# A change to a kernel

A Trainium2 kernel in Tile. Each change is traced through the code before it is run; then its result is given, and at the end why.

## The inputs

From the reference program:

~~~python
D_MODEL = 1024
BATCH = 1
SEQ = 1024
DEPTH = 2
GRID_W = 64
CTX_LEN = 256
MIX_WIDTH = D_MODEL
F_GROUPS = 4
F_CH = MIX_WIDTH // 2 // F_GROUPS
F_WIDTH = F_GROUPS * F_CH
H_DIFF = 4
DH = MIX_WIDTH // 2 // H_DIFF // 2
DV = 2 * DH
QK_WIDTH = H_DIFF * 2 * DH
ATT_WIDTH = H_DIFF * DV
F0 = 0
Q0 = F0 + F_WIDTH
K0 = Q0 + QK_WIDTH
V0 = K0 + QK_WIDTH
G0 = V0 + ATT_WIDTH
EVEN_IN = G0 + MIX_WIDTH
CONV_WIDTH = MIX_WIDTH
CONV_K = 3
ODD_IN = 4 * CONV_WIDTH
N_EVEN = (DEPTH + 1) // 2
N_ODD = DEPTH // 2
ROPE_BASE = 10000.0
Q_BLOCK = 128
EPS = 1e-6
ATTN_SCALE = DH ** -0.5
kernel_name = "hybrid_fourier_diffattn_shortconv_dit"
_drawn_inputs = setup_inputs
def setup_inputs(seed: int = 0) -> dict:
    key = jax.random.key(seed)
    ks = jax.random.split(key, 20)
    f32 = jnp.float32
    D = D_MODEL
    nrm = lambda k, shape, s: (jax.random.normal(k, shape, f32) * s)
    return {
        "x": nrm(ks[0], (BATCH, SEQ, D), 1.0),
        "c": nrm(ks[1], (BATCH, D), 1.0),
        "ctx": nrm(ks[2], (BATCH, CTX_LEN, D), 1.0),
        "c_ctx": nrm(ks[3], (D,), 1.0),
        "norm_g": 1.0 + nrm(ks[4], (DEPTH, D), 0.02),
        "ada_w": nrm(ks[5], (DEPTH, D, 3 * D), D ** -0.5),
        "ada_b": nrm(ks[6], (DEPTH, 3 * D), 0.01),
        "even_w_in": nrm(ks[7], (N_EVEN, D, EVEN_IN), D ** -0.5),
        "even_q_norm": 1.0 + nrm(ks[8], (N_EVEN, DH), 0.02),
        "even_k_norm": 1.0 + nrm(ks[9], (N_EVEN, DH), 0.02),
        "even_lambda_q1": nrm(ks[10], (N_EVEN, DH), 0.1),
        "even_lambda_k1": nrm(ks[11], (N_EVEN, DH), 0.1),
        "even_lambda_q2": nrm(ks[12], (N_EVEN, DH), 0.1),
        "even_lambda_k2": nrm(ks[13], (N_EVEN, DH), 0.1),
        "even_subln": 1.0 + nrm(ks[14], (N_EVEN, DV), 0.02),
        "even_w_out": nrm(ks[15], (N_EVEN, MIX_WIDTH, D), MIX_WIDTH ** -0.5),
        "odd_w_in": nrm(ks[16], (N_ODD, D, ODD_IN), D ** -0.5),
        "odd_conv_w": nrm(ks[17], (N_ODD, CONV_K, CONV_WIDTH), CONV_K ** -0.5),
        "odd_w_out": nrm(ks[18], (N_ODD, CONV_WIDTH, D), CONV_WIDTH ** -0.5),
    }
def setup_inputs(seed=0):
    import zlib
    import numpy as np
    out = dict(_drawn_inputs(seed))
    spreads = {}
    factors = {'even_q_norm': 8.0,
     'even_k_norm': 8.0,
     'even_lambda_q1': 8.0,
     'even_lambda_q2': 3.592,
     'even_subln': 7.583}
    for name, (base, spread) in spreads.items():
        noise = np.random.default_rng([zlib.crc32(name.encode()), seed]).standard_normal(out[name].shape)
        drawn = base * np.exp(spread * noise) if base else spread * noise
        out[name] = __import__('jax').numpy.asarray(drawn.astype(out[name].dtype))
    for name, factor in factors.items():
        out[name] = (out[name] * factor).astype(out[name].dtype)
    return out
~~~

## The kernel

This version passes the check below. Parts that the changes do not touch are left out, as marked.

~~~python
from contextlib import ExitStack
import numpy as np
import concourse.bass as bass
import concourse.tile as tile
from concourse import mybir
F32 = mybir.dt.float32
F32R = mybir.dt.float32r
AF = mybir.ActivationFunctionType
ALU = mybir.AluOpType
AX = mybir.AxisListType
PSUM = bass.MemoryType.PSUM
ENG = mybir.EngineType
MANUAL = {ENG.PE, ENG.DVE, ENG.Activation, ENG.Pool}
P = 128
D = 1024
T = 1024
TC = 256
KT = 8
NTC = TC // P
NK = NTC + T // P
NKEY = NK * P
NH = 4
EPS = 1e-6
LAM0 = 0.2
NB = 512
POOLK = 256
S_C, S_G, S_B, S_CW, S_SUB, S_QG, S_KG, S_L = 0, 16, 32, 80, 104, 105, 169, 233
S_N = 489
def block_kernel(tc, A):
# ... lines 30 to 32 left out
    def opn(name, side="left", space=None):
        kw = dict(name=name, bufs=1, side=side, reuse_waits="tile")
        if space is not None:
            kw["space"] = space
        cm = tc.tile_pool(**kw)
        pools[name] = (cm, cm.__enter__())
        return pools[name][1]
    def cls(*names):
        for n in names:
            pools.pop(n)[0].__exit__(None, None, None)
    f32 = lambda t: t.bitcast(F32)
    const = opn("const")
    wp = opn("w")
    hp = opn("h")
    pst = opn("pst", space=PSUM)
    acc = opn("acc", space=PSUM)
# ... lines 49 to 54 left out
    sel, ident = cst[:, 0:2], cst[:, 2:2 + P]
    ones = const.tile([P, P], F32, name="ones")
    nc.vector.memset(ones, 1.0)
    mhalf = const.tile([P, 8], F32, name="mhalf")
# ... lines 59 to 61 left out
    xs = [[None] * KT for _ in range(2)]
    def load_x(half):
        for k in range(KT):
            t = hp.tile([P, NB], F32, name="xt", tag="h", bufs=33)
            nc.sync.dma_start(out=t, in_=A["xT"][k, :, half * NB:(half + 1) * NB])
            xs[half][k] = t
    cs = const.tile([P, KT, 32], F32, name="cs")
# ... lines 69 to 71 left out
    shiftc = [const.tile([P, KT, 2], F32, name=f"shift{L}") for L in range(2)]
    sc = [const.tile([P, KT, 2], F32, name=f"sc{L}") for L in range(2)]
    gate = [const.tile([P, KT], F32, name=f"gate{L}") for L in range(2)]
    bias1 = const.tile([P, 2, KT], F32, name="bias1")
    nc.vector.tensor_scalar(
        out=bias1, in0=small[:, S_B:S_B + 48].rearrange("p (l k) -> p l k", l=2)[:, :, 8:16],
        scalar1=1.0, scalar2=None, op0=ALU.add)
    def ada_load(L, j):
        ts = []
        for q in range(2):
            t = adap.tile([P, 4, NB], F32, name="ada_raw", bufs=3)
            nc.sync.dma_start(out=t, in_=A["ada"][L, j, q])
            ts.append(t)
        return ts
    def ada_mul(L, j, ts=None):
        ts = ts or ada_load(L, j)
        ps = pst.tile([P, NB], F32, name="ps_ada", tag="t", bufs=2)
        for kk in range(2):
            for i in range(4):
                k = 2 * i + kk
                nc.tensor.matmul(ps[32 * i:32 * i + 32, :], lhsT=cs[:, k, :], rhs=ts[k // 4][:, k % 4, :],
                                 start=kk == 0, stop=kk == 1)
        ev = post.tile([P, NB], F32, name="ada_ev", tag="o", bufs=3)
        nc.scalar.copy(out=ev, in_=ps)
        return ev
    def ada_col(L, j, ev):
        ps2 = pst.tile([P, 8], F32, name="ps_col", tag="t", bufs=2)
# ... lines 99 to 102 left out
        if j < 4:
            ks = slice(2 * j, 2 * j + 2)
            nc.vector.tensor_tensor(
                out=shiftc[L][:, ks, :], in0=p3[:, 0:2, :],
                in1=small[:, bb + 2 * j:bb + 2 * j + 2].unsqueeze(2).broadcast_to([P, 2, 2]), op=ALU.add)
            nc.vector.tensor_tensor(
                out=sc[L][:, ks, :], in0=p3[:, 2:4, :],
                in1=bias1[:, L, ks].unsqueeze(2).broadcast_to([P, 2, 2]), op=ALU.add)
            nc.vector.tensor_tensor(
                out=sc[L][:, ks, :], in0=sc[L][:, ks, :],
                in1=small[:, S_G + 8 * L + 2 * j:S_G + 8 * L + 2 * j + 2].unsqueeze(2).broadcast_to([P, 2, 2]),
                op=ALU.mult)
        else:
            ks = slice(4 * (j - 4), 4 * (j - 4) + 4)
# ... lines 117 to 169 stand in the diff
        hi = pool.tile([P, n], F32R, name="hhi", tag=tag, bufs=bufs)
        nc.scalar.copy(out=hi, in_=x)
        lo = pool.tile([P, n], F32R, name="hlo", tag=tag, bufs=bufs)
        eng.tensor_tensor(out=lo, in0=x, in1=f32(hi), op=ALU.subtract)
        return hi, lo
    post = opn("post", "right")
    lw = post.tile([P, 2, 64], F32, name="lw", tag="sqk", bufs=1)
    l4 = small[:, S_L:S_L + 256].rearrange("p (v d) -> p v d", v=4)
    l2 = const.tile([P, 2], F32, name="l2")
    neglam = const.tile([P, 1], F32, name="neglam")
    nc.vector.tensor_mul(out=lw, in0=l4[:, 0:4:2, :], in1=l4[:, 1:4:2, :])
    nc.vector.tensor_reduce(out=l2, in_=lw, op=ALU.add, axis=AX.X)
    nc.scalar.activation(out=l2, in_=l2, func=AF.Exp)
    nc.vector.tensor_sub(out=neglam, in0=l2[:, 1:2], in1=l2[:, 0:1])
    nc.vector.tensor_scalar(out=neglam, in0=neglam, scalar1=-LAM0, scalar2=None, op0=ALU.add)
    g08 = const.tile([P, 1], F32, name="g08")
    nc.vector.tensor_scalar(out=g08, in0=small[:, S_SUB:S_SUB + 1], scalar1=1.0 - LAM0, scalar2=None, op0=ALU.mult)
    rope = wp.tile([P, 2, KT, 64], F32, name="rope", tag="wraw", bufs=2)
    nc.sync.dma_start(out=rope, in_=A["rope"])
    gains = post.tile([P, 2, 64], F32, name="gains")
    nc.vector.tensor_scalar(out=gains[:, 0, :], in0=small[:, S_QG:S_QG + 64], scalar1=0.125, scalar2=None,
                            op0=ALU.mult)
    nc.vector.tensor_copy(out=gains[:, 1, :], in_=small[:, S_KG:S_KG + 64])
    gt = {}
    for w in range(2):
        t1 = post.tile([P, KT, 64], F32, name=f"gt1_{w}")
        nc.gpsimd.tensor_tensor(out=t1, in0=rope[:, 0], in1=gains[:, w:w + 1, :].broadcast_to([P, KT, 64]),
                                op=ALU.mult)
        t2 = post.tile([P, KT, 64], F32, name=f"gt2_{w}")
# ... lines 199 to 201 left out
        for s in range(2):
            for c in range(2):
                nc.gpsimd.tensor_tensor(out=o4[:, :, c, s, :], in0=i4[:, :, c, s, :],
                                        in1=g4[:, c, 1 - s, :].unsqueeze(1).broadcast_to([P, KT, 16]), op=ALU.mult)
        gt[w] = (t1, t2)
    kd = tc.dram_tile((2, 2 * NH, P, NK, P), F32, name="kd")
    qd = tc.dram_tile((2 * NH, P, KT, P), F32, name="qd")
    vd = tc.dram_tile((NH, P, NK, P), F32, name="vd")
    def proj_step(ps, tt, c, k):
        if tt < NTC:
            hh, hl = (a[:, tt * P:(tt + 1) * P] for a in HC[k])
        else:
            half, o = divmod(tt - NTC, 4)
            hh, hl = (a[:, o * P:(o + 1) * P] for a in H[half][k])
        whi, wlo = (w[:, (k % 2) * NB:(k % 2 + 1) * NB] for w in W[(0, 4, 8, 20)[c] + k // 2])
        nc.tensor.matmul(ps, lhsT=hh, rhs=whi, start=k == 0, stop=False)
        nc.tensor.matmul(ps, lhsT=hh, rhs=wlo, start=False, stop=False)
        nc.tensor.matmul(ps, lhsT=hl, rhs=whi, start=False, stop=k == KT - 1)
    def proj_tok(tt, c):
        ps = acc.tile([P, NB], F32, name="ps_tok", tag="acc", bufs=6)
        for k in range(KT):
            proj_step(ps, tt, c, k)
        return ps
    def qk_a(ps, w, tt):
        sq = post.tile([P, NB], F32, name="sqk", bufs=1)
        nc.scalar.activation(out=sq, in_=ps, func=AF.Square)
        s8 = post.tile([P, 8], F32, name="s8", bufs=2)
        nc.vector.tensor_reduce(out=s8, in_=sq.rearrange("p (a d) -> p a d", d=64), op=ALU.add, axis=AX.X)
        nc.gpsimd.tensor_scalar(out=s8, in0=s8, scalar1=1.0 / 64, scalar2=EPS, op0=ALU.mult, op1=ALU.add)
        nc.gpsimd.tensor_tensor(out=s8, in0=s8, in1=mhalf, op=ALU.pow)
        kn = post.tile([P, NB], F32, name="kn", bufs=2)
        k3 = kn.rearrange("p (a d) -> p a d", d=64)
        nc.vector.tensor_tensor(out=k3, in0=ps.rearrange("p (a d) -> p a d", d=64),
                                in1=s8.unsqueeze(2).broadcast_to([P, 8, 64]), op=ALU.mult)
        ctx_ = w == 1 and tt < NTC
        if not ctx_:
            t = tt - NTC
            t1, t2 = gt[w]
            o = post.tile([P, NB], F32, name="ko", tag="o", bufs=3)
            o5 = o.rearrange("p (a c s j) -> p a c s j", a=8, c=2, s=2)
            k5 = kn.rearrange("p (a c s j) -> p a c s j", a=8, c=2, s=2)
            g2 = t2[:, t, :].rearrange("p (c s j) -> p c s j", c=2, s=2)
            for s in range(2):
                nc.vector.tensor_tensor(out=o5[:, :, :, s, :], in0=k5[:, :, :, 1 - s, :],
                                        in1=g2[:, :, s, :].unsqueeze(1).broadcast_to([P, 8, 2, 16]), op=ALU.mult)
            nc.vector.tensor_tensor(out=k3, in0=k3, in1=t1[:, t:t + 1, :].broadcast_to([P, 8, 64]), op=ALU.mult)
        ods = []
        for b in range(2):
            od = post.tile([P, 4, 2, 64], F32, name="od", bufs=4)
            kb = k3[:, 4 * b:4 * b + 4, :]
            if ctx_:
                nc.vector.tensor_tensor(out=od[:, :, 0, :], in0=kb, op=ALU.mult,
                                        in1=gains[:, 1:2, :].broadcast_to([P, 4, 64]))
# ... lines 255 to 257 left out
            nc.scalar.copy(out=od[:, :, 1, :], in_=od[:, :, 0, :])
            ods.append(od)
        return ods, w, tt
    def qk_b(ods, w, tt):
        for b, od in enumerate(ods):
            pt = pst.tile([P, NB], F32, name="ps_t", tag="t", bufs=2)
            for a in range(4):
                nc.tensor.transpose(pt[:, a * P:(a + 1) * P], od[:, a].rearrange("p r d -> p (r d)"), ident)
            th = post.tile([P, NB], F32R, name="th", tag="th", bufs=2)
            nc.scalar.copy(out=th, in_=pt)
            ab = slice(4 * b, 4 * b + 4)
            v = lambda t: t.rearrange("p (a d) -> p a d", a=4)
            if w == 1:
                tl = post.tile([P, NB], F32R, name="tl", tag="tl", bufs=2)
                nc.vector.tensor_sub(out=tl, in0=pt, in1=f32(th))
                nc.sync.dma_start(out=kd[0, ab, :, tt, :].rearrange("a p d -> p a d"), in_=v(f32(th)))
                nc.sync.dma_start(out=kd[1, ab, :, tt, :].rearrange("a p d -> p a d"), in_=v(f32(tl)))
            else:
                nc.vector.tensor_sub(out=th[64:128, :], in0=pt[64:128, :], in1=f32(th[64:128, :]))
# ... lines 277 to 306 stand in the diff
    first = list(range(6))
    accs = [acc.tile([P, NB], F32, name="ps_tok", tag="acc", bufs=6) for _ in first]
    fins = []
    def mod0(j):
        for k in (2 * j, 2 * j + 1):
            HC[k] = modulated(xc[k], TC, 0, k, 1, hcp, "hc", 17)
        for k in (2 * j, 2 * j + 1):
            H[0][k] = modulated(xs[0][k], NB, 0, k, 0, hp, "h", 33)
    def steps(j, tiles):
# ... lines 316 to 343 stand in the diff
    for k in range(KT):
        H[1][k] = modulated(xs[1][k], NB, 0, k, 0, hp, "h", 33, nc.vector if k % 2 else nc.gpsimd)
    adas = [(0, 4), (0, 5)] + [(1, j) for j in range(6)]
    evs = []
    alds = [ada_load(*adas[0])]
    def ada_some():
        if evs:
            ada_col(*evs.pop())
        if adas:
            L, j = adas.pop(0)
# ... lines 354 to 361 stand in the diff
    for tt in range(len(first), NK):
        fins.append(qk_a(proj_tok(tt, 0), 1, tt))
        qk_b(*fins.pop(0))
    wnext(2)
# ... lines 366 to 371 stand in the diff
        nc.sync.dma_start(out=vd[:, :, tt, :].rearrange("h p d -> p h d"),
# ... lines 373 to 389 stand in the diff
        ps = acc.tile([P, NB], F32, name="ps_feat", tag="acc", bufs=6)
        whi, wlo = w
        for k in range(KT):
            a, b = whi[:, k * P:(k + 1) * P], wlo[:, k * P:(k + 1) * P]
            nc.tensor.matmul(ps, lhsT=a, rhs=rhs[half][k][0], start=k == 0, stop=False)
            nc.tensor.matmul(ps, lhsT=a, rhs=rhs[half][k][1], start=False, stop=False)
            nc.tensor.matmul(ps, lhsT=b, rhs=rhs[half][k][0], start=False, stop=k == KT - 1)
        return ps
    def gate_tile(f, pool, bufs=2):
        w = W[12 + f]
        for half in range(2):
            ps = proj_feat(w, H, half)
            s = pool.tile([P, NB], F32, name="sg_o", tag="o", bufs=bufs)
            nc.scalar.activation(out=s, in_=ps, func=AF.Silu)
            nc.sync.dma_start(out=sgd[f, :, half * NB:(half + 1) * NB], in_=s)
            if fins:
                qk_b(*fins.pop(0))
            if evs:
                ada_some()
    gate_tile(0, post, 3)
    cls("post", "hc", "ada")
    fod = tc.dram_tile((4, P, T), F32, name="fod")
    ftab = opn("ftab", "right")
    tabs = ftab.tile([P, 4, 4, NB], F32R, name="tabs")
    for i in range(4):
        nc.gpsimd.dma_start(out=tabs[:, i], in_=A["dft"][i])
    ftx = ftab.tile([P, NB + 2], F32R, name="ftx")
    nc.gpsimd.dma_start(out=ftx, in_=A["dftx"])
    zodd, alt = ftx[:, 0:NB], ftx[:, NB:NB + 2]
    cht = ftab.tile([P, 4, P], F32R, name="cht")
    nc.gpsimd.dma_start(out=cht, in_=A["dftc"])
    ge = opn("ge", "right")
    for f in range(1, KT):
        wnext()
        gate_tile(f, ge)
    wnext(4)
    EO = [ftab.tile([P, 4, NB], F32R, name=f"eo{i}") for i in range(4)]
    for n in range(4):
        psa = proj_tok(NTC + n, 3)
        a = ge.tile([P, NB], F32, name="fa", bufs=2)
        nc.scalar.copy(out=a, in_=psa)
        psb = proj_tok(NTC + n + 4, 3)
        for i, op in enumerate((ALU.add, ALU.subtract)):
            e = ge.tile([P, NB], F32, name=f"fe{i}", bufs=1)
            nc.vector.tensor_tensor(out=e, in0=a, in1=psb, op=op)
            nc.scalar.copy(out=EO[2 * i][:, n, :], in_=e)
# ... lines 436 to 442 stand in the diff
        hi = pool.tile([P, n], F32R, name=name + "h", bufs=bufs)
        nc.scalar.copy(out=hi, in_=src)
        lo = pool.tile([P, n], F32R, name=name + "l", bufs=bufs)
        nc.vector.tensor_sub(out=lo, in0=src, in1=f32(hi))
        return hi, lo
    def fft_a(g):
        cs_ = slice(g * P, (g + 1) * P)
        sg = fev.tile([P, T], F32, name="sgf", bufs=1)
        nc.sync.dma_start(out=sg, in_=sgd[g])
        pc = acc.tile([P, NB], F32, name="ps_gc", tag="acc", bufs=6)
        ps = acc.tile([P, NB], F32, name="ps_gs", tag="acc", bufs=6)
        p5 = pst.tile([P, 8], F32, name="ps_g5", tag="t", bufs=2)
        for i, (pp, th, tl) in enumerate(((pc, 0, 1), (ps, 2, 3))):
            for n in range(4):
                xh, xl = EO[2 * i][:, n, cs_], EO[2 * i + 1][:, n, cs_]
                nc.tensor.matmul(pp, lhsT=xh, rhs=tabs[:, th, n], start=n == 0, stop=False)
                nc.tensor.matmul(pp, lhsT=xh, rhs=tabs[:, tl, n], start=False, stop=False)
                nc.tensor.matmul(pp, lhsT=xl, rhs=tabs[:, th, n], start=False, stop=i == 1 and n == 3)
# ... lines 461 to 463 left out
            if i == 0:
                nc.tensor.matmul(pp, lhsT=EO[2][:, 0, cs_], rhs=zodd, start=False, stop=False)
                nc.tensor.matmul(pp, lhsT=EO[3][:, 0, cs_], rhs=zodd, start=False, stop=True)
        ch, cl = split(fev, pc, NB, "gc", 2)
        sh, sl = split(fev, ps, NB, "gs", 2)
        dh, dl = split(fev, p5[:, 0:2], 2, "g5", 2)
        return g, sg, ch, cl, sh, sl, dh, dl
    def fft_b(g, sg, ch, cl, sh, sl, dh, dl):
        pe = acc.tile([P, NB], F32, name="ps_fe", tag="acc", bufs=6)
        po = acc.tile([P, NB], F32, name="ps_fo", tag="acc", bufs=6)
        p6 = pst.tile([P, 8], F32, name="ps_f5", tag="t", bufs=2)
        for pp, a, b, i, n in ((pe, ch, cl, 0, NB), (po, sh, sl, 2, NB), (p6, dh, dl, 0, 2)):
            nc.tensor.matmul(pp[:, :n], lhsT=cht[:, i], rhs=a, start=True, stop=False)
            nc.tensor.matmul(pp[:, :n], lhsT=cht[:, i + 1], rhs=a, start=False, stop=False)
            nc.tensor.matmul(pp[:, :n], lhsT=cht[:, i], rhs=b, start=False, stop=True)
        e = fev.tile([P, NB], F32, name="fee", bufs=1)
        nc.scalar.copy(out=e, in_=pe)
        fo = fev.tile([P, T], F32, name="fo", bufs=2)
        nc.vector.tensor_sub(out=fo[:, 0:NB], in0=e, in1=po)
        nc.vector.tensor_add(out=fo[:, NB:T], in0=e, in1=po)
        nc.vector.tensor_copy(out=fo[:, NB:NB + 1], in_=p6[:, 0:1])
        nc.vector.tensor_mul(out=fo, in0=fo, in1=sg)
        nc.sync.dma_start(out=fod[g], in_=fo)
    prev = None
    for g in range(5):
        cur = fft_a(g) if g < 4 else None
        if prev is not None:
            fft_b(*prev)
        prev = cur
    man.__exit__(None, None, None)
# ... lines 494 to 499 stand in the diff
    S = [sco.tile([P, 3 * NB], F32, name=f"S{m}") for m in range(2)]
    NG = 2 * NH
    NQ = 4 * NG
    preps, tiles, z0s, groups = {}, {}, {}, {}
    def att_prep(h):
        v = ap_.tile([P, NKEY], F32, name="v", bufs=2)
        ks, qs = [], []
        for m in range(2):
            a = 2 * h + m
            qq = ap_.tile([P, T], F32R, name="qq", bufs=4)
            nc.gpsimd.dma_start(out=qq, in_=qd[a].rearrange("p t d -> p (t d)"))
            kk = [ap_.tile([P, NKEY], F32R, name=n, bufs=4) for n in ("kh", "kl")]
            for i in range(2):
                nc.gpsimd.dma_start(out=kk[i], in_=kd[i, a].rearrange("p t d -> p (t d)"))
            ks.append(kk)
            qs.append(qq)
        nc.sync.dma_start(out=v, in_=vd[h].rearrange("p t d -> p (t d)"))
        preps[h] = (ks, qs, v)
    def score(i, m):
        ks, qs, _ = preps[i // 8]
        q = qs[m][:, (i % 8) * P:(i % 8 + 1) * P]
        for c0, cn in CH:
            kc = slice(c0, c0 + cn)
            nc.tensor.matmul(S[m][:, kc], lhsT=q, rhs=ks[m][0][:, kc], start=True, stop=False)
            nc.tensor.matmul(S[m][:, kc], lhsT=q, rhs=ks[m][1][:, kc], start=False, stop=True)
    def rowmax(i, m):
        nm = av.tile([P, 1], F32, name=f"nm{m}", bufs=2)
# ... lines 527 to 533 stand in the diff
            z = z0s[i // 4][:, i % 4:i % 4 + 1]
        else:
            z = av.tile([P, 1], F32, name="z1", bufs=2)
        nc.scalar.activation(out=p, in_=S[m][:, :NKEY], func=AF.Exp, bias=tiles.pop((i, m, "nm")), accum_out=z)
        tiles[i, m] = (p, z)
    def combine(i):
        p0, z0 = tiles[i, 0]
        p1, z1 = tiles.pop((i, 1))
        c = av.tile([P, 1], F32, name="cc", bufs=2)
        nc.vector.reciprocal(out=c, in_=z1)
        nc.vector.scalar_tensor_tensor(out=c, in0=c, scalar=neglam, in1=z0, op0=ALU.mult, op1=ALU.mult)
        ks = slice(NKEY - POOLK, NKEY)
        if POOLK:
            nc.gpsimd.tensor_tensor(out=p1[:, ks], in0=p1[:, ks], in1=c.broadcast_to([P, POOLK]), op=ALU.mult)
            nc.gpsimd.tensor_tensor(out=p0[:, ks], in0=p0[:, ks], in1=p1[:, ks], op=ALU.add)
        ks = slice(0, NKEY - POOLK)
# ... lines 550 to 556 stand in the diff
        nc.scalar.copy(out=at, in_=pt)
        groups[g, k] = at
    def unit_a(g, k):
        if k == 0:
            groups[g] = pst.tile([P, NB], F32, name="ps_av", tag="t", bufs=2)
        v = preps[g // 2][2]
        nc.tensor.matmul(groups[g], lhsT=v[:, k * P:(k + 1) * P], rhs=groups.pop((g, k)),
                         start=k == 0, stop=k == NK - 1)
    def units(g, what):
        if 0 <= g < NG:
            for w in what.split():
                (unit_t if w[0] == "t" else unit_a)(g, int(w[1:]))
    def fin_a(g):
        f, half = NH + g // 2, g % 2
# ... lines 571 to 579 stand in the diff
        nc.gpsimd.tensor_scalar(out=zz, in0=zz, scalar1=EPS, scalar2=None, op0=ALU.mult)
        groups[g, "f"] = [sg, o, sq, zz]
    def fin_b(g):
        sg, o, sq, zz = groups[g, "f"]
        ps = pst.tile([P, 8], F32, name="ps_ss", tag="t", bufs=2)[:, 0:4]
        for t in range(4):
            nc.tensor.matmul(ps[:, t:t + 1], lhsT=sq[:, t * P:(t + 1) * P], rhs=ones_dv, start=True, stop=True)
        nc.vector.tensor_tensor(out=zz, in0=ps, in1=zz, op=ALU.add)
        nc.gpsimd.tensor_tensor(out=zz, in0=zz, in1=mhalf[:, 0:4], op=ALU.pow)
        dg = av.tile([P, NB], F32, name="odg", bufs=2)
        nc.gpsimd.tensor_tensor(out=dg.rearrange("p (t q) -> p t q", t=4),
                                in0=ident.unsqueeze(1).broadcast_to([P, 4, P]),
                                in1=zz.unsqueeze(2).broadcast_to([P, 4, P]), op=ALU.mult)
        groups[g, "f"].append(dg)
    def fin_c(g):
        dg = groups[g, "f"][4]
        psr = pst.tile([P, NB], F32, name="ps_r", tag="t", bufs=2)
        nc.tensor.matmul(psr, lhsT=ones, rhs=dg, start=True, stop=True)
        groups[g, "f"].append(psr)
    def fin_d(g):
        f, half = NH + g // 2, g % 2
        sg, o, _, _, _, psr = groups.pop((g, "f"))
        nc.vector.scalar_tensor_tensor(out=o, in0=o, scalar=g08, in1=psr, op0=ALU.mult, op1=ALU.mult)
        nc.gpsimd.tensor_tensor(out=o, in0=o, in1=sg, op=ALU.mult)
        yh = yao.tile([P, NB], F32R, name="yh", tag="y", bufs=16)
        nc.scalar.copy(out=yh, in_=o)
        yl = yao.tile([P, NB], F32R, name="yl", tag="y", bufs=16)
        nc.gpsimd.tensor_tensor(out=yl, in0=o, in1=f32(yh), op=ALU.subtract)
# ... lines 608 to 616 stand in the diff
                att_prep(i // 8 + 1)
            if r == 1 and 0 <= g - 2 < NG:
                fin_b(g - 2)
            if on:
                score(i, 0)
            if 0 < i <= NQ:
                expo(i - 1, 1)
            units(g - 1 if r else g - 2, U1[r])
            if r == 0 and 0 <= g - 2 < NG:
                fin_a(g - 2)
            if on:
                rowmax(i, 0)
            if 0 < i <= NQ:
                combine(i - 1)
            if on:
                expo(i, 0)
# ... lines 633 to 702 stand in the diff
            elif i == 1:
                nc.vector.tensor_mul(out=u[:, hs], in0=u[:, hs], in1=ps)
            elif i == 2:
                nc.scalar.activation(out=s[:, hs], in_=ps, func=AF.Silu)
            else:
                nc.vector.tensor_mul(out=b[:, hs], in0=s[:, hs], in1=ps)
        v = cp.tile([P, T], F32, name="v", bufs=1)
        cw = [small[:, S_CW + 3 * ct + i:S_CW + 3 * ct + i + 1] for i in range(3)]
        nc.vector.tensor_scalar(out=v, in0=u, scalar1=cw[1], scalar2=None, op0=ALU.mult)
        for i, pairs in ((0, ((1, 0, 512), (513, 514, 510), (1023, 512, 1))),
                         (2, ((0, 1, 512), (514, 513, 510), (512, 1023, 1)))):
            for d, q, n in pairs:
                nc.vector.scalar_tensor_tensor(out=v[:, d:d + n], in0=u[:, q:q + n], scalar=cw[i],
                                               in1=v[:, d:d + n], op0=ALU.mult, op1=ALU.add)
        for half in range(2):
            nc.vector.tensor_mul(out=v[:, hsl[half]], in0=v[:, hsl[half]], in1=b[:, hsl[half]])
            yh = y1p.tile([P, NB], F32R, name="yh", tag="y", bufs=32)
            nc.scalar.copy(out=yh, in_=v[:, hsl[half]])
            yl = y1p.tile([P, NB], F32R, name="yl", tag="y", bufs=32)
# ... lines 722 to 737 stand in the diff
    b = a.view(np.uint32)
    r = (b + 0x7FF + ((b >> 12) & 1)) & np.uint32(0xFFFFF000)
    return r.astype(np.uint32).view(np.float32)
def _split(a):
    h = _hi(a)
    return h, _hi((a - h).astype(np.float32))
def _constants():
    f = np.float32
    sel = np.zeros((P, 2), f)
    for i in range(4):
# ... lines 748 to 758 left out
    C, S = np.cos(ang), np.sin(ang)
    C[0] = (np.arange(512) % 2 == 0)
    t = []
    for a in (C, S):
        for q in _split(a):
            t.append(q.reshape(4, P, 512).transpose(1, 0, 2))
# ... lines 765 to 773 left out
def _layout(i):
    x = {k: np.asarray(v) for k, v in i.items()}
    d = {}
    d["xT"] = x["x"][0][_PERM].T.reshape(8, P, T)
    d["ctxT"] = x["ctx"][0].T.reshape(8, P, TC)
    col = lambda v: v.reshape(-1, P).T
    rep = lambda v: np.broadcast_to(v.reshape(1, -1), (P, v.size))
    cc = np.stack([x["c"][0], x["c_ctx"]], 1).reshape(8, P, 2).transpose(1, 0, 2).reshape(P, 16)
    cw = x["odd_conv_w"][0].T.reshape(8, P, 3).transpose(1, 0, 2).reshape(P, 24)
# ... lines 783 to 792 left out
    d["wtok"] = np.stack([wi[:, c:c + 512].reshape(4, 2, P, 512).transpose(0, 2, 1, 3).reshape(4, P, 1024)
# ... lines 794 to 801 left out
def kernel(**inputs):
# ... lines 803 to 805 left out
    arrays, A = {}, {}
    for name, a in _layout(inputs).items():
        arrays[f"in_{name}_dram"] = a
        A[name] = nc.dram_tensor(f"in_{name}_dram", a.shape, mybir.dt.from_np(a.dtype), kind="ExternalInput").ap()
    A["out"] = nc.dram_tensor("out_0_dram", (KT, P, T), F32, kind="ExternalOutput").ap()
# ... lines 811 to 817 left out
~~~

## The check

Each version is built for the chip and then run in the instruction-level simulator with its race detector on. The run must end, and the outputs must be finite and agree with the reference within bounds. A version can fail by a data race, a semaphore race, a deadlock, NaN or inf, wrong values, a read of memory that it has not written, or a refusal by the build. The simulator fills memory that was never written with NaN and refuses most reads of bytes that still belong to an earlier tile. Tile gives a tile its slot at its first write; tiles of one tag take their slots in the order in which the code first writes them, while other ready work may be reordered; a deadlock over slots is found when the kernel is built.

## Change 1, to the kernel above

~~~diff
--- before.py
+++ after.py
@@ -117,53 +117,52 @@
             nc.vector.tensor_tensor(
                 out=gate[L][:, ks], in0=p3[:, :, 0],
                 in1=small[:, bb + 16 + 4 * (j - 4):bb + 16 + 4 * (j - 4) + 4], op=ALU.add)
-    wpools = [[wp, 6, 2]]
-    wq, wdone = [], []
-    def wraw(src, n=P * KT):
-        pool, nhi, nraw = wpools[0]
-        wpools.append(wpools.pop(0))
-        raw = pool.tile([P, n], F32, name="wraw", bufs=nraw)
-        nc.sync.dma_start(out=raw, in_=src)
-        wq.append((raw, pool, nhi, n))
-    def wsplit(eng=nc.gpsimd):
-        raw, pool, nhi, n = wq.pop(0)
-        hi = pool.tile([P, n], F32R, name="whi", bufs=nhi)
-        nc.scalar.copy(out=hi, in_=raw)
-        lo = pool.tile([P, n], F32R, name="wlo", bufs=nhi)
-        eng.tensor_tensor(out=lo, in0=raw, in1=f32(hi), op=ALU.subtract)
-        return hi, lo
-    def wload(src, eng=nc.gpsimd):
-        wraw(src)
-        return wsplit(eng)
-    def rms_bcast(pool, acc_sq, n, width, name):
+    wpools = [[wp, 6]]
+    wq, W, wsrc = [], [], []
+    def wraw():
+        if wsrc:
+            raw = wp.tile([P, P * KT], F32, name="wraw", bufs=2)
+            nc.sync.dma_start(out=raw, in_=wsrc.pop(0))
+            wq.append(raw)
+    def wnext(n=1, eng=nc.gpsimd):
+        for _ in range(n):
+            if not wq:
+                return
+            raw = wq.pop(0)
+            pool, nhi = wpools[0]
+            wpools.append(wpools.pop(0))
+            hi = pool.tile([P, P * KT], F32R, name="whi", bufs=nhi)
+            nc.scalar.copy(out=hi, in_=raw)
+            lo = pool.tile([P, P * KT], F32R, name="wlo", bufs=nhi)
+            eng.tensor_tensor(out=lo, in0=raw, in1=f32(hi), op=ALU.subtract)
+            W.append((hi, lo))
+            wraw()
+    def rms_sum(tiles, n, pool):
+        ps = pst.tile([P, 8], F32, name="ps_ss", tag="t", bufs=2)
+        for k, t in enumerate(tiles):
+            sq = pool.tile([P, NB], F32, name="sq", tag="o", bufs=3)
+            nc.scalar.activation(out=sq[:, :n], in_=t, func=AF.Square)
+            for i in range(n // P):
+                nc.tensor.matmul(ps[:, i:i + 1], lhsT=sq[:, i * P:(i + 1) * P], rhs=ones[:, 0:1],
+                                 start=k == 0, stop=k == len(tiles) - 1)
+        return ps
+    def rms_diag(ps, n, pool, tag):
         nt = n // P
-        ps = pst.tile([P, 8], F32, name="ps_ss", tag="t", bufs=2)
-        for t in range(nt):
-            nc.tensor.matmul(ps[:, t:t + 1], lhsT=acc_sq[:, t * P:(t + 1) * P], rhs=ones[:, 0:1],
-                             start=True, stop=True)
-        rs = pool.tile([P, 8], F32, name="rs", bufs=2)
-        nc.vector.tensor_scalar(out=rs[:, :nt], in0=ps[:, :nt], scalar1=1.0 / width, scalar2=EPS,
+        rs = const.tile([P, 4], F32, name="rs", bufs=2)
+        nc.vector.tensor_scalar(out=rs[:, :nt], in0=ps[:, :nt], scalar1=1.0 / D, scalar2=EPS,
                                 op0=ALU.mult, op1=ALU.add)
         nc.gpsimd.tensor_tensor(out=rs[:, :nt], in0=rs[:, :nt], in1=mhalf[:, :nt], op=ALU.pow)
-        dg = pool.tile([P, NB], F32, name="dg", tag="sqk", bufs=1)
-        for t in range(nt):
-            nc.vector.tensor_scalar(out=dg[:, t * P:(t + 1) * P], in0=ident, scalar1=rs[:, t:t + 1], scalar2=None,
-                                    op0=ALU.mult)
+        dg = pool.tile([P, NB], F32, name="dg", tag=tag[0], bufs=tag[1])
+        nc.vector.tensor_tensor(out=dg[:, :n].rearrange("p (t q) -> p t q", t=nt),
+                                in0=ident.unsqueeze(1).broadcast_to([P, nt, P]),
+                                in1=rs[:, :nt].unsqueeze(2).broadcast_to([P, nt, P]), op=ALU.mult)
+        return dg
+    def rms_rows(dg, n, pool, tag):
         psr = pst.tile([P, NB], F32, name="ps_r", tag="t", bufs=2)
         nc.tensor.matmul(psr[:, :n], lhsT=ones, rhs=dg[:, :n], start=True, stop=True)
-        r = pool.tile([P, NB], F32, name=name, tag="tl", bufs=2)
+        r = pool.tile([P, NB], F32, name="r", tag=tag[0], bufs=tag[1])
         nc.scalar.copy(out=r[:, :n], in_=psr[:, :n])
         return r
-    def sumsq(pool, tiles, n, eng=nc.vector):
-        a = pool.tile([P, NB], F32, name="ssq", tag="th", bufs=2)
-        for k, t in enumerate(tiles):
-            if k == 0:
-                nc.scalar.activation(out=a[:, :n], in_=t, func=AF.Square)
-            else:
-                s = post.tile([P, NB], F32, name="sq", tag="o", bufs=3)
-                nc.scalar.activation(out=s[:, :n], in_=t, func=AF.Square)
-                eng.tensor_tensor(out=a[:, :n], in0=a[:, :n], in1=s[:, :n], op=ALU.add)
-        return a
     def modulated(x, n, L, k, col, pool, tag, bufs, eng=nc.vector):
         nc.scalar.activation(out=x, in_=x, func=AF.Identity, scale=sc[L][:, k, col:col + 1],
                              bias=shiftc[L][:, k, col:col + 1])
@@ -277,30 +276,23 @@
                 nc.sync.dma_start(out=qd[ab, :, tt - NTC, :].rearrange("a p d -> p a d"), in_=v(f32(th)))
     man = tc.manual_schedule(engines={ENG.PE})
     man.__enter__()
-    wsrc = [A["wtok"][c, q] for c in range(3) for q in range(4)] + [A["wg"][f] for f in range(KT)] \
+    wsrc += [A["wtok"][c, q] for c in range(3) for q in range(4)] + [A["wg"][f] for f in range(KT)] \
         + [A["wtok"][3, q] for q in range(4)]
-    W = []
-    def wnext(n=1):
-        for _ in range(n):
-            if wq:
-                W.append(wsplit())
-            if wsrc:
-                wraw(wsrc.pop(0))
     HC = [None] * KT
     H = [[None] * KT for _ in range(2)]
-    def normed(tiles, n, eng=nc.vector):
-        r = rms_bcast(post, sumsq(post, tiles, n, eng), n, D, "r")
+    def normed(tiles, n):
+        r = rms_rows(rms_diag(rms_sum(tiles, n, post), n, post, ("sqk", 1)), n, post, ("tl", 2))
         for t in tiles:
-            eng.tensor_tensor(out=t, in0=t, in1=r[:, :n], op=ALU.mult)
+            nc.vector.tensor_tensor(out=t, in0=t, in1=r[:, :n], op=ALU.mult)
     xc = []
     for k in range(KT):
         t = hcp.tile([P, TC], F32, name="xc", tag="hc", bufs=17)
         nc.sync.dma_start(out=t, in_=A["ctxT"][k])
         xc.append(t)
-    wraw(wsrc.pop(0))
+    wraw()
     load_x(0)
     araw = {0: ada_load(0, 0)}
-    wraw(wsrc.pop(0))
+    wraw()
     araw[1] = ada_load(0, 1)
     normed(xc, TC)
     normed(xs[0], NB)
@@ -316,28 +308,26 @@
         for i in tiles:
             for k in (2 * j, 2 * j + 1):
                 proj_step(accs[i], first[i], 0, k)
-    W.append(wsplit())
+    wnext()
     ev = ada_mul(0, 0, araw[0])
     ada_col(0, 0, ev)
     mod0(0)
-    wraw(wsrc.pop(0))
-    W.append(wsplit())
+    wnext()
     for j in range(4):
         steps(j, (0, 1))
         if j < 3:
             ev = ada_mul(0, j + 1, araw[j + 1])
         if j == 0:
+            load_x(1)
             araw[2] = ada_load(0, 2)
-            load_x(1)
         if j == 1:
-            wraw(wsrc.pop(0))
             araw[3] = ada_load(0, 3)
         steps(j, (2, 3))
         if j < 3:
             ada_col(0, j + 1, ev)
             mod0(j + 1)
         if j in (0, 1):
-            W.append(wsplit())
+            wnext()
         if j == 2:
             normed(xs[1], NB)
         steps(j, (4, 5))
@@ -354,8 +344,6 @@
             evs.append((L, j, ada_mul(L, j, alds.pop())))
             if adas:
                 alds.append(ada_load(*adas[0]))
-    for _ in range(2):
-        wraw(wsrc.pop(0))
     wnext(2)
     for i, tt in enumerate(first):
         fins.append(qk_a(accs[i], 1, tt))
@@ -366,6 +354,8 @@
     for tt in range(NK):
         if tt == 1:
             wnext(2)
+        if tt % 2 == 1:
+            ada_some()
         ps = proj_tok(tt, 1)
         v = post.tile([P, NB], F32, name="vo", tag="o", bufs=3)
         nc.scalar.copy(out=v, in_=ps)
@@ -373,17 +363,15 @@
                           in_=v.rearrange("p (h d) -> p h d", h=NH))
         if fins:
             qk_b(*fins.pop(0))
-        if tt % 2 == 1:
-            ada_some()
     wnext(2)
     for tt in range(NTC, NK):
         if tt == NTC + 1:
             wnext(2)
+        if tt % 2 == 1:
+            ada_some()
         fins.append(qk_a(proj_tok(tt, 2), 0, tt))
         if len(fins) > 2:
             qk_b(*fins.pop(0))
-        if tt % 2 == 1:
-            ada_some()
     wnext(3)
     sgd = tc.dram_tile((KT, P, T), F32, name="sgd")
     def proj_feat(w, rhs, half):
@@ -436,7 +424,12 @@
             nc.vector.tensor_sub(out=EO[2 * i + 1][:, n, :], in0=e, in1=f32(EO[2 * i][:, n, :]))
     cls("h", "w")
     wp = opn("w")
-    wpools[:] = [[wp, 2, 2]]
+    wpools[:] = [[wp, 2]]
+    del W[:]
+    wsrc += [A["wo0"][f] for _ in range(2) for f in range(KT)] \
+        + [A["wodd"][ct, i] for ct in range(KT) for i in (1, 2, 3, 0)] + [A["wo1"][f] for f in range(KT)]
+    wraw()
+    wraw()
     ap_ = opn("at")
     fev = opn("fev", "right")
     def split(pool, src, n, name, bufs=1):
@@ -494,6 +487,7 @@
     cls("acc", "fev", "ge", "ftab")
     sco = opn("sco", space=PSUM)
     yao = opn("yao", "right")
+    pp = opn("pp", "right")
     av = opn("av", "right")
     Yh, Yl = [[None] * KT for _ in range(2)], [[None] * KT for _ in range(2)]
     CH = ((0, 512), (512, 512), (1024, 256))
@@ -527,7 +521,7 @@
         nc.vector.tensor_reduce(out=nm, in_=S[m][:, :NKEY], op=ALU.max, axis=AX.X, negate=True)
         tiles[i, m, "nm"] = nm
     def expo(i, m):
-        p = av.tile([P, NKEY], F32, name=f"p{m}", bufs=(8, 2)[m])
+        p = (pp, av)[m].tile([P, NKEY], F32, name=f"p{m}", bufs=(8, 2)[m])
         if m == 0:
             if i % 4 == 0:
                 z0s[i // 4] = av.tile([P, 4], F32, name="z0", bufs=3)
@@ -550,7 +544,10 @@
         nc.vector.scalar_tensor_tensor(out=p0[:, ks], in0=p1[:, ks], scalar=c, in1=p0[:, ks], op0=ALU.mult,
                                        op1=ALU.add)
     def unit_t(g, k):
-        pt = pst.tile([P, NB], F32, name="ps_t", tag="t", bufs=2)
+        if g == NG - 1:
+            pt = S[k % 2][:, (k // 2 % 3) * NB:(k // 2 % 3 + 1) * NB]
+        else:
+            pt = pst.tile([P, NB], F32, name="ps_t", tag="t", bufs=2)
         for i in range(4):
             nc.tensor.transpose(pt[:, i * P:(i + 1) * P], tiles[4 * g + i, 0][0][:, k * P:(k + 1) * P], ident)
         at = av.tile([P, NB], F32, name="aT", bufs=3)
@@ -571,9 +568,10 @@
         sg = av.tile([P, NB], F32, name="sga", bufs=2)
         nc.sync.dma_start(out=sg, in_=sgd[f, :, half * NB:(half + 1) * NB])
         o = av.tile([P, NB], F32, name="o", bufs=2)
-        nc.scalar.copy(out=o, in_=groups.pop(g))
+        pav = groups.pop(g)
+        nc.scalar.copy(out=o, in_=pav)
         sq = av.tile([P, NB], F32, name="osq", bufs=1)
-        nc.gpsimd.tensor_tensor(out=sq, in0=o, in1=o, op=ALU.mult)
+        nc.scalar.activation(out=sq, in_=pav, func=AF.Square)
         zz = av.tile([P, 4], F32, name="zz", bufs=2)
         z0 = z0s.pop(g)
         nc.gpsimd.tensor_tensor(out=zz, in0=z0, in1=z0, op=ALU.mult)
@@ -608,9 +606,16 @@
         Yh[half][f], Yl[half][f] = yh, yl
     U1 = ("a7 t9 a8 a9", "t1 a0", "a2 t4", "t6 a5")
     U2 = ("t0", "t2 a1 t3", "a3 t5 a4", "t7 a6 t8")
+    def fo_split(src, tiles4):
+        for j, (half, g) in enumerate(tiles4):
+            yh, yl = (t[:, (j % 2) * NB:(j % 2 + 1) * NB] for t in tiles4[half, g])
+            nc.scalar.copy(out=yh, in_=src[half, g])
+            nc.gpsimd.tensor_tensor(out=yl, in0=src[half, g], in1=f32(yh), op=ALU.subtract)
+            Yh[half][g], Yl[half][g] = yh, yl
     with tc.manual_schedule(engines=MANUAL):
         att_prep(0)
-        for i in range(NQ + 6):
+        wnext(2)
+        for i in range(NQ + 5):
             g, r = divmod(i, 4)
             on = i < NQ
             if i % 8 == 1 and i // 8 + 1 < NH:
@@ -633,70 +638,118 @@
             if on:
                 score(i, 1)
                 rowmax(i, 1)
-            if r == 0 and 0 <= g - 3 < NG:
+            if i == NQ:
+                src, ys = {}, {}
+                for g2 in (0, 2):
+                    st = av.tile([P, NKEY], F32, name="src", tag="p1", bufs=2)
+                    yt = [pp.tile([P, NKEY], F32R, name="yfo", tag="p0", bufs=8) for _ in range(2)]
+                    for j in range(2):
+                        src[0, g2 + j] = st[:, j * NB:(j + 1) * NB]
+                        ys[0, g2 + j] = yt
+                        nc.sync.dma_start(out=src[0, g2 + j], in_=fod[g2 + j, :, 0:NB])
+            if r == 0 and 0 <= g - 3 < NG - 2:
                 fin_c(g - 3)
                 fin_d(g - 3)
             units(g - 1, U2[r])
-        fin_c(NG - 1)
-        fin_d(NG - 1)
-    cls("sco", "at", "av")
+            if i == NQ + 1:
+                fin_c(NG - 2)
+                fin_d(NG - 2)
+            if i == NQ + 2:
+                fo_split(src, ys)
+    cls("sco")
+    man = tc.manual_schedule(engines={ENG.PE})
+    man.__enter__()
     acc = opn("acc", space=PSUM)
-    yfo = opn("yfo", "right")
-    for g in range(4):
-        for half in range(2):
-            src = yfo.tile([P, NB], F32, name="src", bufs=4)
-            nc.sync.dma_start(out=src, in_=fod[g, :, half * NB:(half + 1) * NB])
-            yh = yfo.tile([P, NB], F32R, name="yh", tag="y", bufs=16)
-            nc.scalar.copy(out=yh, in_=src)
-            yl = yfo.tile([P, NB], F32R, name="yl", tag="y", bufs=16)
-            nc.vector.tensor_sub(out=yl, in0=src, in1=f32(yh))
-            Yh[half][g], Yl[half][g] = yh, yl
-    hp = opn("h")
-    mp = opn("m", "right")
-    Y = [[(Yh[half][k], Yl[half][k]) for k in range(KT)] for half in range(2)]
+    Y = [[None] * KT for _ in range(2)]
     x1d = tc.dram_tile((KT, P, T), F32, name="x1d")
     x1 = [[None] * KT for _ in range(2)]
-    ssq = [mp.tile([P, NB], F32, name=f"x1ss{half}") for half in range(2)]
-    for half in range(2):
-        hs = slice(half * NB, (half + 1) * NB)
-        for f in range(KT):
-            w = wload(A["wo0"][f])
-            xr = mp.tile([P, NB], F32, name="xr", bufs=2)
-            nc.sync.dma_start(out=xr, in_=A["xT"][f, :, hs])
-            ps = proj_feat(w, Y, half)
-            t = hp.tile([P, NB], F32, name="x1", tag="h", bufs=33)
-            nc.vector.scalar_tensor_tensor(out=t, in0=ps, scalar=gate[0][:, f:f + 1], in1=xr, op0=ALU.mult,
-                                           op1=ALU.add)
-            x1[half][f] = t
-            nc.sync.dma_start(out=x1d[f, :, hs], in_=t)
-            if f == 0:
-                nc.scalar.activation(out=ssq[half], in_=t, func=AF.Square)
-            else:
-                s = mp.tile([P, NB], F32, name="x1sq", bufs=2)
-                nc.scalar.activation(out=s, in_=t, func=AF.Square)
-                nc.vector.tensor_add(out=ssq[half], in0=ssq[half], in1=s)
     H1 = [[None] * KT for _ in range(2)]
-    for half in range(2):
-        r = rms_bcast(mp, ssq[half], NB, D, "r")
+    ps0 = {}
+    hsl = [slice(0, NB), slice(NB, T)]
+    def out0(half, f, ps):
+        xr = mp.tile([P, NB], F32, name="xr", bufs=2)
+        nc.sync.dma_start(out=xr, in_=A["xT"][f, :, hsl[half]])
+        t = hp.tile([P, NB], F32, name="x1", tag="h", bufs=33)
+        nc.vector.scalar_tensor_tensor(out=t, in0=ps, scalar=gate[0][:, f:f + 1], in1=xr, op0=ALU.mult,
+                                       op1=ALU.add)
+        x1[half][f] = t
+        nc.sync.dma_start(out=x1d[f, :, hsl[half]], in_=t)
+        if f == 0:
+            nc.scalar.activation(out=ssq[half], in_=t, func=AF.Square)
+        else:
+            s = mp.tile([P, NB], F32, name="x1sq", bufs=1)
+            nc.scalar.activation(out=s, in_=t, func=AF.Square)
+            nc.gpsimd.tensor_tensor(out=ssq[half], in0=ssq[half], in1=s, op=ALU.add)
+    def stats1(half):
+        ps = pst.tile([P, 8], F32, name="ps_ss", tag="t", bufs=2)
+        for i in range(4):
+            nc.tensor.matmul(ps[:, i:i + 1], lhsT=ssq[half][:, i * P:(i + 1) * P], rhs=ones[:, 0:1],
+                             start=True, stop=True)
+        return rms_diag(ps, NB, mp, ("xr", 2))
+    def mod1(half, dg):
+        r = rms_rows(dg, NB, mp, ("r", 1))
         for k in range(KT):
             nc.vector.tensor_mul(out=x1[half][k], in0=x1[half][k], in1=r)
             H1[half][k] = modulated(x1[half][k], NB, 1, k, 0, hp, "h", 33)
-    cls("m", "yfo", "yao")
+    ybuf = [(Yh[0][k], Yl[0][k]) for k in range(KT)]
+    def y0(half, ks):
+        for k in ks:
+            Y[half][k] = (Yh[half][k], Yl[half][k])
+    y0(0, range(KT))
+    pend = [proj_feat(W[0], Y, 0), proj_feat(W[1], Y, 0)]
+    fin_b(NG - 1)
+    wnext()
+    pend.append(proj_feat(W[2], Y, 0))
+    fin_c(NG - 1)
+    fin_d(NG - 1)
+    cls("at", "av")
+    yfo = opn("yfo", "right")
+    mp = opn("m")
+    hp = opn("h")
+    ssq = [mp.tile([P, NB], F32, name=f"x1ss{half}") for half in range(2)]
+    src, ys = {}, {}
+    for g2 in (0, 2):
+        st = yfo.tile([P, T], F32, name="src", bufs=2)
+        yt = [yfo.tile([P, T], F32R, name="yfo", bufs=4) for _ in range(2)]
+        for j in range(2):
+            src[1, g2 + j] = st[:, j * NB:(j + 1) * NB]
+            ys[1, g2 + j] = yt
+            nc.sync.dma_start(out=src[1, g2 + j], in_=fod[g2 + j, :, NB:T])
+    fo_split(src, ys)
+    for half in range(2):
+        y0(half, range(KT))
+        for f in range(KT):
+            if half == 0 or f < KT - 1:
+                wnext()
+            if pend:
+                ps = pend.pop(0)
+            else:
+                ps = proj_feat(W[half * KT + f], Y, half)
+            out0(half, f, ps)
+            if half == 1 and f == 0:
+                dg = stats1(0)
+            if half == 1 and f == 1:
+                mod1(0, dg)
+    cls("yfo", "pp", "yao")
     w2 = opn("w2")
-    wpools.append([w2, 2, 1])
+    wpools.append([w2, 2])
     y1p = opn("y1", "right")
     cp = opn("cv", "right")
     Y1 = [[None] * KT for _ in range(2)]
-    hsl = [slice(0, NB), slice(NB, T)]
     for ct in range(KT):
-        ws = [wload(A["wodd"][ct, i]) for i in (1, 2, 3, 0)]
         u = cp.tile([P, T], F32, name="u", bufs=1)
         s = cp.tile([P, T], F32, name="s", bufs=1)
         b = cp.tile([P, T], F32, name="b", bufs=1)
         order = [(i, half) for half in range(2) for i in range(4)] if ct == 0 else \
                 [(i, half) for i in range(4) for half in range(2)]
         for i, half in order:
-            ps = proj_feat(ws[i], H1, half)
+            if ct == 0 and half == 1 and i == 0:
+                mod1(1, dg)
+            if half == 0:
+                wnext(eng=nc.vector)
+            ps = proj_feat(W[16 + 4 * ct + i], H1, half)
+            if ct == 0 and half == 0 and i == 1:
+                dg = stats1(1)
             hs = hsl[half]
             if i == 0:
                 nc.scalar.copy(out=u[:, hs], in_=ps)
@@ -722,16 +775,18 @@
             nc.vector.tensor_sub(out=yl, in0=v[:, hsl[half]], in1=f32(yh))
             Y1[half][ct] = (yh, yl)
     for f in range(KT):
-        w = wload(A["wo1"][f])
+        w = W[48 + f]
+        wnext(eng=nc.vector)
         for half in range(2):
-            xr = cp.tile([P, NB], F32, name="xr1", bufs=2)
+            xr = mp.tile([P, NB], F32, name="xr", bufs=2)
             nc.sync.dma_start(out=xr, in_=x1d[f, :, hsl[half]])
             ps = proj_feat(w, Y1, half)
             o = cp.tile([P, NB], F32, name="out", bufs=2)
             nc.vector.scalar_tensor_tensor(out=o, in0=ps, scalar=gate[1][:, f:f + 1], in1=xr, op0=ALU.mult,
                                            op1=ALU.add)
             nc.sync.dma_start(out=A["out"][f, :, hsl[half]], in_=o)
-    cls("cv", "y1", "w2", "h", "w", "acc", "pst", "const")
+    man.__exit__(None, None, None)
+    cls("cv", "y1", "w2", "h", "m", "w", "acc", "pst", "const")
 _PERM = np.concatenate([np.arange(512), [512], np.arange(1023, 512, -1)])
 def _hi(a):
     a = np.ascontiguousarray(a, np.float32)
~~~

### Trace

1. Hunks in order.
 - Weights: `wraw`/`wnext` replace `wsplit`/`wload`. Raw tiles stay in `wp` (tag wraw, 2 slots). `whi`/`wlo` rotate over `wpools`, with 6 slots each in `wp` at first.
 - Norm: `rms_sum`, `rms_diag`, `rms_rows` replace `sumsq`/`rms_bcast`. They use `pst` tag t, `post` tags o, sqk and tl, and `rs` in const.
 - Prologue: `wraw()`/`wnext()` calls; `load_x(1)` moves ahead of `ada_load(0, 2)`; `ada_some` moves earlier in two loops.
 - Second weight phase: `wpools[:] = [[wp, 2]]`, `del W[:]`, and 16 + 32 + 8 = 56 sources.
 - Attention: `p0` moves to pool `pp`; the last group's transposes go into `S`; the square moves to ScalarE; `fo_split` and the loop end change.
 - Tail: PE manual order; `pend`, `out0`, `stats1`, `mod1`; then the odd layer with `W[16 + 4 * ct + i]`, and `W[48 + f]`.

2. First weight phase. Two `wraw()` calls fill `wq`. Each `wnext` pops one raw tile and loads the next. Counts are 1, 2, then 4 after j = 0 and 1, then 6, 8 before V, 10, 12 before Q, 14, 17, and 24 after gate f = 7. V reads W[4..7], Q reads W[8..11], gates read W[12..19] and the Fourier projection reads W[20..23]. The later `wnext(4)` finds `wq` empty and returns. With 6 slots, W[23] replaces W[17], whose gate was f = 5. This phase closes.

3. Norm sums. In `rms_sum`, k is outer and i is inner: `nc.tensor.matmul(ps[:, i:i + 1], ..., start=k == 0, stop=k == len(tiles) - 1)`. Does each column keep its partial sum? All columns lie in one bank, and all four quadrants are written. The Trainium skill's PSUM page says a first matmul clears the written bits over its whole bank in those quadrants.
 For n = 512 and k = 0: i = 0 sets column 0; i = 1 clears that bit and sets column 1; after i = 3 only column 3 is set. At k = 1, columns 0, 1 and 2 have clear bits and overwrite. Only column 3 accumulates. Columns 0 to 2 therefore hold seven of the eight tiles' squares, and r is too large by about sqrt(8/7), or 7 percent, for 384 of 512 tokens. For n = 256 only column 0 loses its first tile. This is a wrong-value fault if the kernel reaches execution on a chip. `stats1` is not affected, because each of its matmuls has both start and stop.

4. Prologue moves. `load_x(1)` fills tag h; with 16 x tiles and 4 H tiles the 33 slots suffice. `ada_load` still uses three slots, released by `ada_mul`. Moving `ada_some` ahead of `proj_tok` changes the PE order, but `ada_some` reads only its own loads and `cs`. These close.

5. Attention end. NQ = 32 and i runs to 36. Is everything consumed? At i = 36, g = 9 and r = 0: `units(7, "a7 t9 a8 a9")` and then `fin_a(7)`. `fin_a(6)` is at i = 32, `fin_b(6)` and `fin_c(6)`/`fin_d(6)` are at i = 33, and `fin_b(7)` onwards come after the loop. `Yh[0][7]` comes from g = 6 and `Yh[0][0..3]` from `fo_split` at i = 34, both before `y0(0, range(KT))`.
 Last-group transposes into `S` start with t0 at i = 32, after `expo(31, 1)` in the same trip has been issued. Tile tracks the write after that read. Each target is one 512-column bank. The ScalarE square reads `pav` in PSUM, which is legal. Tags p0 (8 slots: four live for g = 7, four for `yfo`) and p1 (2 slots) fit, since g = 6's last transpose is at i = 32. This place closes.

6. Pool stacking. `at` is the top of the left side and `av` of the right when they close; `yfo`, `pp`, `yao` close in reverse order; w2, h, m, w do as well. Space totals cannot be formed, because pool sizes and sides depend on parts left out.

7. Second weight phase, first half. `wnext(2)` in attention makes W[0], W[1]; one more before the third `pend` makes W[2], reusing W[0] after its projection. In the loop for half 0, f = 2 makes W[5], which needs the slot of W[3]; W[3] is projected at f = 3. Does that lock up? Only the PE is under manual order, and `proj_feat(W[3], ...)` needs only W[3], so the PE goes on and W[5]'s copy waits. No cycle arises here.

8. Count at the pool change. Made so far: 2 + 1 + 8 (half 0) + 7 (half 1, f < 7) = 18, that is W[0] to W[17], all in `wp`, because `wpools` has one entry until `wpools.append([w2, 2])`. W[16] and W[17] thus fill both `whi` slots and both `wlo` slots of `wp`. They are the odd layer's first two weights.

9. Odd layer, ct = 0. The order is (0,0), (1,0), (2,0), (3,0), (0,1), (1,1), (2,1), (3,1) as (i, half). At (0,0), `wnext` takes `wpools[0]`, which is `wp`, then rotates: W[18] goes to `wp`. At (1,0) W[19] goes to `w2`, at (2,0) W[20] to `wp`, at (3,0) W[21] to `w2`.
 W[18] needs a `wp` slot, hence the release of W[16] or W[17]. A release follows all accesses of a tile. W[16] is read at (0,0) and again at (0,1): `ps = proj_feat(W[16 + 4 * ct + i], H1, half)`. W[17] is read at (1,0) and again at (1,1).
 Can (0,1) run before W[18] is used? `man = tc.manual_schedule(engines={ENG.PE})` is still entered, so PE instructions keep program order. The projection (2,0) reads W[18] and stands before (0,1). So W[18] waits for (0,1), (0,1) waits for (2,0) on the PE, and (2,0) waits for W[18].

10. Escape test for that cycle. Would the other pool help? `w2` has two empty slots, but the tile was requested from `wp`. Could W[18] replace an older tile? W[14] and W[15] already gave their slots to W[16] and W[17]. The removed code made four weights at once, two in each pool, after all of wo0 had been read, so the same reading order was safe. Nothing opens the cycle.

11. Later trips. For ct ≥ 1 half is inner, so a weight is released after two consecutive projections. The last index is W[55] and 56 sources exist; that bookkeeping is right.

12. Weighing. The slot cycle of step 9 holds on every schedule that respects the PE order, and it is found when the kernel is built. The fault of step 3 would show only in a run that comes later. The forecast is a deadlock over the `whi` slots of `wp` at W[18].

Verdict before the run: it deadlocks (chance of passing: 3 in 100).

### Result

The version deadlocked.

~~~text
DeadlockException: Deadlock detected!
Tile whi_5880 (needed by I-5881, InstTensorCopy from kernel.py::135) is waiting for a slot of tag 'whi' (without tag= or offset=, a tile's tag is its name) of pool 'w' (bufs=2); all of that tag's slots are held by whi_5754, whi_5793.
Tile wraw_5916 (needed by I-5917, InstDMACopy from kernel.py::125) is waiting for a slot of tag 'wraw' (without tag= or offset=, a tile's tag is its name) of pool 'w' (bufs=2); all of that tag's slots are held by wraw_5758, wraw_5884.
Tile xr_7999 (needed by I-8000, InstDMACopy from kernel.py::782) is waiting for a slot of tag 'xr' (without tag= or offset=, a tile's tag is its name) of pool 'm' (bufs=2); all of that tag's slots are held by dg_5951, xr_7969.
If the tiles on a line above must be live at the same time, raise bufs= for their tag or give some of them another tag.
  line 866, in kernel: with tile.TileContext(nc) as tc:
~~~

## Trying a fix

Step 9 found it: whi_5880 is W[18], while whi_5754 and whi_5793 are W[16] and W[17], filling bufs=2 of pool w; the wraw and xr lines follow from it. W[18] and W[19] must both use w2. Step 3's cleared sums need one start per bank.

~~~diff
--- before.py
+++ after.py
@@ -145,5 +145,5 @@
             for i in range(n // P):
                 nc.tensor.matmul(ps[:, i:i + 1], lhsT=sq[:, i * P:(i + 1) * P], rhs=ones[:, 0:1],
-                                 start=k == 0, stop=k == len(tiles) - 1)
+                                 start=k == 0 and i == 0, stop=k == len(tiles) - 1)
         return ps
     def rms_diag(ps, n, pool, tag):
@@ -733,5 +733,5 @@
     cls("yfo", "pp", "yao")
     w2 = opn("w2")
-    wpools.append([w2, 2])
+    wpools[:] = [[w2, 2], [w2, 2], [wp, 2], [wp, 2]]
     y1p = opn("y1", "right")
     cp = opn("cv", "right")
~~~

W[18] and W[19] take the two empty w2 slots, so half 0 finishes; W[20] and W[21] wait in w only for (0,1) and (1,1), which need neither. Later weights reuse the slot of four before. No space is added. The single start clears the bank once, and the manual PE order keeps it first. The remaining risk is a hidden fault in the unbuilt tail or in the rewritten attention end. Chance of passing: 80 in 100.

The patched version stopped with an error in the simulator.

~~~text
RuntimeError: I-212: start=False matmul into ps_ss_180 outside an open accumulation group in that PSUM bank (none started, already stopped, or the data belongs to another group): missing start=True?
~~~

### A second try, on top of the first

The first try's cause for the deadlock was right: the build now completes and the simulator runs. Its patch fell short by leaving a stop on every column. The message gives two numbers: tile ps_ss_180 and matmul I-212. Assuming ids run on by one as in whi_5880 and I-5881, each k in normed(xc, TC) takes four: sq, the Square, two matmuls. k = 0 takes 181 to 184 and k = 7 takes 209 to 212. So I-211 is column 0 with stop set, which closes the bank's group, and I-212 is column 1 with start=False, after that stop. The columns share one group since the first try gave them one start. A repair must close it once, at the last matmul of k and i. The stats1 and fin_b columns each start and stop alone.

~~~diff
--- before.py
+++ after.py
@@ -145,5 +145,6 @@
             for i in range(n // P):
                 nc.tensor.matmul(ps[:, i:i + 1], lhsT=sq[:, i * P:(i + 1) * P], rhs=ones[:, 0:1],
-                                 start=k == 0 and i == 0, stop=k == len(tiles) - 1)
+                                 start=k == 0 and i == 0,
+                                 stop=k == len(tiles) - 1 and i == n // P - 1)
         return ps
     def rms_diag(ps, n, pool, tag):
~~~

The group opens at the first matmul and closes at the last, for two columns in ctx and four in x, and rms_diag reads only afterwards. By the assumed count fifteen matmuls were accepted before I-212, columns without a start of their own included, so that form is legal. The flag costs no space or slot. A fault later in the run, in the attention end or the tail, could still show, since execution stopped early. Chance of passing: 83 in 100.

The patched version passed the check.

The build ends and the run passes with both repairs together, though not on a chip. That bears out the misplaced stop. That the build went on after the first try bears out the slot cycle alone; no run showed step 3's wrong sums, which rest on the PSUM page. The second try by itself moves only the stop flag: by that page it changes nothing on the chip, where the slots and the sums are mended by the first try's two hunks. The two tries together take back no other line of the change. The printed lines show no other place to mend.

## Why change 1 failed

The rule for the slots, from the code and the first message: a slot is freed only after its tile's last reader, so a weight needed before that reader in the PE's order must come from another slot. Before the change, ct 0's four `ws` came from two pools, two from each.

The rule for the sums, from the PSUM page of the Trainium skill and the second message: when the accumulations of several columns that share a bank and quadrants are interleaved, no start may fall while another column's sum is still open; here they form one group. One start opens it, since each start clears the whole bank's bits in the quadrants written. Columns that are each finished before the next one starts may have a start of their own, because a start clears bits and not data. For the simulator a stop closes it, and a later matmul without start is refused; on the chip, by that page, the stop has no effect. The removed `rms_bcast` was safe because `sumsq` had already added the tiles, so each column was a single matmul with `start=True, stop=True`.

On a chip. The build stops while the instructions are being ordered, so no program exists and nothing reaches a chip.

The trace in hindsight. Steps 8 to 10 decided it, and they hold: the first message names pool 'w', bufs=2, with two holders.

Step 4 is false in "reads only its own loads and `cs`": `ada_some` also calls `ada_col`, whose printed lines read `small`, `bias1` and `sc`. The order conclusion does not hang on it.

Step 3 named a second fault, in the matmul of `rms_sum`. Step 3 looked at the start alone; once the start was single, the stop on every column was refused.

Step 6 left the space totals open because they rest on left-out lines. The patched version builds and passes with the same pools.

To carry over. When weights are made one at a time from rotating pools and a manual PE order reads several before returning to the first, check which pool the next weight is taken from, and that its slot is not held by a weight whose last read stands behind the new one's first read. When the accumulations of several columns of one PSUM bank are interleaved in the same quadrants, check that no start falls while another column's sum is still open: one start at the first matmul of all, and, for the simulator, one stop at the last.
